# A change to a kernel

A Trainium2 kernel in Tile for eight cores. Each change is traced through the code before it is run; then its result is given, and at the end why.

## The inputs

From the reference program:

~~~python
D_MODEL = 2048
BATCH = 1
SEQ = 256
DEPTH = 1
CHUNK = 64
N_META = 16
ATT_HEADS = 16
ATT_HEAD_DIM = 128
ATT_WIDTH = ATT_HEADS * ATT_HEAD_DIM
CONV_WIDTH = D_MODEL
CONV_GROUPS = 16
CONV_K = 3
Q_BLOCK = 128
EPS = 1e-6
_IN_SIZES = (ATT_WIDTH, ATT_WIDTH, ATT_WIDTH, ATT_HEADS, ATT_WIDTH,
             CONV_WIDTH, CONV_WIDTH, CONV_WIDTH, CONV_WIDTH, D_MODEL, D_MODEL)
N_IN = 4 * ATT_WIDTH + ATT_HEADS + 4 * CONV_WIDTH + 2 * D_MODEL
kernel_name = "fox_shortconv_gated_hybrid_block"
_drawn_inputs = setup_float32
def setup_float32(seed: int = 0) -> dict:
    key = jax.random.key(0)
    ks = jax.random.split(key, 11)
    f32 = jnp.float32
    x = jax.random.normal(ks[0], (BATCH, SEQ, D_MODEL), f32)
    meta_tokens = jax.random.normal(ks[1], (N_META, D_MODEL), f32)
    norm_gain = 1.0 + 0.01 * jax.random.normal(ks[2], (DEPTH, D_MODEL), f32)
    w_in = jax.random.normal(ks[3], (DEPTH, D_MODEL, N_IN), f32) * D_MODEL ** -0.5
    b_f = (jnp.linspace(1.0, 6.0, ATT_HEADS, dtype=f32)[None, :]
           + 0.1 * jax.random.normal(ks[4], (DEPTH, ATT_HEADS), f32))
    conv_w = jax.random.normal(ks[5], (DEPTH, CONV_K, CONV_WIDTH), f32) * CONV_K ** -0.5
    w_att_o = jax.random.normal(ks[6], (DEPTH, ATT_WIDTH, D_MODEL), f32) * ATT_WIDTH ** -0.5
    w_conv_o = jax.random.normal(ks[7], (DEPTH, CONV_WIDTH, D_MODEL), f32) * CONV_WIDTH ** -0.5
    w_out = jax.random.normal(ks[8], (DEPTH, D_MODEL, D_MODEL), f32) * D_MODEL ** -0.5
    final_gain = 1.0 + 0.01 * jax.random.normal(ks[9], (D_MODEL,), f32)
    return {"x": x, "meta_tokens": meta_tokens, "norm_gain": norm_gain, "w_in": w_in,
            "b_f": b_f, "conv_w": conv_w, "w_att_o": w_att_o, "w_conv_o": w_conv_o,
            "w_out": w_out, "final_gain": final_gain}
def setup_float32(seed=0):
    import zlib
    import numpy as np
    out = dict(_drawn_inputs(seed))
    spreads = {}
    factors = {}
    for name, (base, spread) in spreads.items():
        noise = np.random.default_rng([zlib.crc32(name.encode()), seed]).standard_normal(out[name].shape)
        drawn = base * np.exp(spread * noise) if base else spread * noise
        out[name] = __import__('jax').numpy.asarray(drawn.astype(out[name].dtype))
    for name, factor in factors.items():
        out[name] = (out[name] * factor).astype(out[name].dtype)
    return out
def setup_inputs():
    return {k: jnp.asarray(v).astype(jnp.bfloat16) for k, v in setup_float32(0).items()}
~~~

## The kernel

This version passes the check below.

~~~python
import concourse.bass as bass
from concourse import mybir
from concourse.replica_groups import get_cc_xor_peer_info
from concourse.masks import make_causal_mask, make_identity, make_upper_triangular
AF = mybir.ActivationFunctionType
ALU = mybir.AluOpType
BF = mybir.dt.bfloat16
F32 = mybir.dt.float32
AX = mybir.AxisListType
D = 2048
KB = 16
NM = 16
L = 256
T = NM + L
EPS = 1e-6
OFF = dict(q=0, k=2048, v=4096, f=6144, z=6160, u=8208, gb=10256, gc=12304, zc=14352, ma=16400, mc=18448)
def input_shard_spec():
    r8 = ("core_a", "core_b", "hbm")
    return {
        "b_f": (None, r8),
        "conv_w": (None, None, r8),
        "w_att_o": (None, None, r8),
        "w_conv_o": (None, None, r8),
    }
def kernel(tc, ins, outs):
    nc = tc.nc
    out = outs[0]
    with (
        tc.sbuf_pool(name="const", bufs=1) as cp,
        tc.sbuf_pool(name="wts", bufs=1) as wp,
        tc.sbuf_pool(name="act", bufs=1) as ap_,
        tc.sbuf_pool(name="tmp", bufs=2) as tp,
        tc.tile_pool(name="dram", bufs=1, space=bass.MemoryType.DRAM) as dp,
        tc.psum_pool(name="psp", bufs=4) as psp,
        tc.psum_pool(name="psa", bufs=2) as psa,
        tc.psum_pool(name="pst", bufs=2) as pst,
    ):
        with tc.manual_schedule():
            _body(tc, nc, ins, out, cp, wp, ap_, tp, dp, psp, psa, pst)
def _body(tc, nc, ins, out, cp, wp, ap_, tp, dp, psp, psa, pst):
    ALL = [list(range(8))]
    PIECES = [(0, 128), (128, 64), (192, 64)]
    TOK = [(0, NM), (NM, 128), (NM + 128, 128)]
    x = ins["x"]
    xr = ap_.tile([128, 2, D], BF, name="xr")
    mr = ap_.tile([128, 2, 128], BF, name="mr")
    gc_rows = cp.tile([16, 128], BF, name="gc_rows")
    def load_x(eng, c):
        s = bass.ts(c, 512)
        eng.dma_start(out=xr[:, :, s], in_=x[0, :, s].rearrange("(t p) d -> p t d", p=128))
    load_x(nc.sync, 0)
    load_x(nc.sync, 1)
    nc.scalar.dma_start(out=gc_rows[:], in_=ins["norm_gain"][0].rearrange("(a b) -> a b", b=128))
    nc.scalar.preload_act_table_set("natural_log_exp_and_others")
    warm = cp.tile([128, 512], BF, name="warm", tag="sqjB")
    nc.vector.memset(warm[:], 0.0)
    wps = psa.tile([128, 512], F32, name="att")
    for i in range(7):
        nc.tensor.matmul(wps[:], lhsT=warm[:, 0:128], rhs=warm[:], start=True, stop=True)
    ident = cp.tile([128, 128], BF, name="ident")
    make_identity(nc, ident[:])
    for h in range(2):
        nc.gpsimd.dma_start(out=mr[:, h, :], in_=ins["meta_tokens"][:, bass.ts(h, 1024)].rearrange("t (k c) -> k t c", k=8))
    bfb = cp.tile([128, 2], BF, name="bfb")
    fgb = cp.tile([128, 128], BF, name="fgb")
    fgw = cp.tile([128, 256], BF, name="fgw")
    cw_rows = cp.tile([6, 128], BF, name="cw_rows")
    vs = [ap_.tile([128, 256], BF, name=f"v{i}") for i in range(3)]
    nc.gpsimd.memset(vs[0][:], 0.0)
    mm = cp.tile([128, 128], BF, name="mm")
    make_causal_mask(nc, mm[:], mask_val=-1e30)
    tri = cp.tile([128, T], BF, name="tri")
    nc.vector.memset(tri[:, 128:T], 1.0)
    make_upper_triangular(nc, tri[:, 0:128])
    msx = cp.tile([128, 3], F32, name="msx")
    nc.vector.memset(msx[:], 1.0)
    ssx = cp.tile([128, 2], F32, name="ssx")
    mhalf = cp.tile([128, 3], F32, name="mhalf")
    nc.vector.memset(mhalf[:], -0.5)
    epst = cp.tile([128, 1], F32, name="epst")
    nc.vector.memset(epst[:], EPS)
    fl = cp.tile([128, 3, 2], F32, name="fl")
    nc.vector.memset(fl[:], 0.0)
    nlp = cp.tile([128, 3, 128], BF, name="nlp")
    nc.vector.memset(nlp[:], 0.0)
    cb = cp.tile([128, T], BF, name="cb")
    nc.vector.memset(cb[:], 0.0)
    identf = cp.tile([128, 128], F32, name="identf")
    nc.vector.tensor_copy(out=identf[:], in_=ident[:])
    selv = cp.tile([128, 2], F32, name="selv")
    nc.vector.tensor_tensor(out=selv[:], in0=ident[:, 0:2], in1=ident[:, 32:34], op=ALU.add)
    nc.vector.tensor_tensor(out=selv[:], in0=selv[:], in1=ident[:, 64:66], op=ALU.add)
    sel = [cp.tile([128, 128], BF, name=f"sel{h}") for h in range(2)]
    for h in range(2):
        nc.vector.tensor_copy(out=sel[h][:], in_=selv[:, h : h + 1].to_broadcast([128, 128]))
    msel = cp.tile([128, NM], F32, name="msel")
    nc.vector.tensor_reduce(out=msel[:], in_=identf[:].rearrange("p (k t) -> p t k", k=8), op=ALU.add, axis=AX.X)
    onesb = cp.tile([128, 128], BF, name="onesb")
    nc.vector.memset(onesb[:], 1.0)
    pid = nc.sync.partition_id()
    W = {}
    win = ins["w_in"][0].rearrange("(k p) n -> p k n", p=128)
    issued = []
    def wdma(out_, in_):
        d = nc.sync.dma_start(out=out_, in_=in_)
        if len(issued) >= 3:
            tc.add_manual_dep(d.ins, issued[-3].ins.name, mybir.DependencyInfo(mybir.DependencyClass.Sync, mybir.DependencyReason.DATA), reason="weight stream depth")
        issued.append(d)
    def wtile(key, h):
        if key not in W:
            n = 258 if key == "v" else 256
            W[key] = [wp.tile([128, 8, n], BF, name=f"w_{key}{i}") for i in range(2)]
        return W[key][h]
    def load_w(key, h):
        t = wtile(key, h)
        wdma(t[:, :, 0:256], win[:, 8 * h : 8 * h + 8, bass.ds(pid * 256 + OFF[key], 256)])
        if key == "v":
            with nc.allow_non_contiguous_dma(reason="two forget columns"):
                wdma(t[:, :, 256:258], win[:, 8 * h : 8 * h + 8, bass.ds(pid * 2 + OFF["f"], 2)])
    def load_o(key, src):
        v = src[0].rearrange("(k p) n -> p k n", p=128)
        for h in range(2):
            wdma(wtile(key, h)[:], v[:, 8 * h : 8 * h + 8, :])
    for h in range(2):
        for key in ("q", "k"):
            load_w(key, h)
            if h == 0 and key == "q":
                load_x(nc.sync, 2)
                load_x(nc.sync, 3)
    nc.gpsimd.dma_start(out=bfb[:], in_=ins["b_f"][0:1, :].to_broadcast([128, 2]))
    for key in ("u", "v", "gc", "z", "gb", "zc", "ma", "mc"):
        for h in range(2):
            load_w(key, h)
        if key == "v":
            nc.gpsimd.dma_start(out=cw_rows[:], in_=ins["conv_w"][0].rearrange("j (a b) -> (j a) b", b=128))
    for h in range(2):
        wdma(fgw[:, bass.ts(h, 128)], ins["final_gain"][bass.ds(pid * 128 + 1024 * h, 128)].unsqueeze(0).to_broadcast([128, 128]))
        wdma(fgb[64 * h : 64 * h + 64, :], ins["final_gain"][bass.ds(pid * 128 + 1024 * h, 128)].unsqueeze(0).to_broadcast([64, 128]))
    load_o("ao", ins["w_att_o"])
    load_o("co", ins["w_conv_o"])
    vo = ins["w_out"][0].rearrange("(k p) n -> p k n", p=128)
    def load_wo(h, after=None):
        for g in range(2):
            wdma(wtile("wo", h)[:, :, bass.ts(g, 128)], vo[:, 8 * h : 8 * h + 8, bass.ds(pid * 128 + 1024 * g, 128)])
            if after is not None:
                tc.add_manual_dep(issued[-1].ins, after.ins.name, mybir.DependencyInfo(mybir.DependencyClass.Sync, mybir.DependencyReason.DATA), reason="exchange first")
    load_wo(0)
    xres0 = ap_.tile([128, 2, 128], BF, name="xres0")
    xres = ap_.tile([64, 2, 2, 128], BF, name="xres")
    xv = x[0].rearrange("(i t) (h c) -> t i h c", t=64, h=2)
    for g in range(2):
        nc.sync.dma_start(out=xres0[:, g, :], in_=x[0, 0:128, bass.ds(pid * 128 + 1024 * g, 128)])
        nc.sync.dma_start(out=xres[:, :, g, :], in_=xv[:, 2:4, g, bass.ds(pid * 128, 128)])
    def wk(key, kb):
        return W[key][kb // 8][:, kb % 8, :]
    gps = pst.tile([128, 16], BF, name="tr")
    nc.tensor.transpose(gps[:], gc_rows[:], ident[0:16, 0:16])
    gv = cp.tile([128, 16], F32, name="gv")
    nc.vector.tensor_copy(out=gv[:], in_=gps[:])
    hT = ap_.tile([128, KB, T], BF, name="hT")
    def meta_t():
        ps = pst.tile([128, 2, 128], BF, name="tr")
        for h in range(2):
            nc.tensor.transpose(ps[:, h, :], mr[:, h, :], ident[:])
        nc.vector.tensor_tensor(out=hT[:, :, 0:NM], in0=ps[:].rearrange("p h (k t) -> p (h k) t", k=8), in1=gv[:].unsqueeze(2).to_broadcast([128, KB, NM]), op=ALU.mult)
    def x_t(kp):
        pool, nm_ = (pst, "tr") if kp >= 2 else (psp, "proj")
        ps = pool.tile([128, 2, L], BF, name=nm_)
        for e in range(2):
            c = bass.ts(2 * kp + e, 128)
            nc.tensor.transpose(ps[:, e, 0:128], xr[:, 0, c], ident[:])
            nc.tensor.transpose(ps[:, e, 128:L], xr[:, 1, c], ident[:])
        if kp < 4:
            nc.tensor.matmul(wps[:, 0:128], lhsT=warm[:, 0:128], rhs=warm[:, 0:128], start=True, stop=True)
        if kp % 2 == 0:
            nc.vector.tensor_tensor(out=hT[:, 2 * kp : 2 * kp + 2, NM:T], in0=ps[:], in1=gv[:, 2 * kp : 2 * kp + 2].unsqueeze(2).to_broadcast([128, 2, L]), op=ALU.mult)
        else:
            for e in range(2):
                kb = 2 * kp + e
                if kb == 15:
                    nc.vector.tensor_scalar(out=hT[:, kb, NM:T], in0=ps[:, e, :], scalar1=gv[:, kb : kb + 1], scalar2=None, op0=ALU.mult)
                else:
                    nc.scalar.activation(hT[:, kb, NM:T], ps[:, e, :], AF.Copy, scale=gv[:, kb : kb + 1])
    for kp in range(4):
        if kp == 2:
            meta_t()
        x_t(kp)
    def proj(key, j, lo, n):
        ps = psp.tile([128, n], F32, name="proj")
        for kb in range(KB):
            nc.tensor.matmul(ps[:], lhsT=wk(key, kb)[:, bass.ts(j, 128)], rhs=hT[:, kb, lo : lo + n], start=(kb == 0), stop=(kb == KB - 1))
        return ps
    def f32t(n, nm):
        return tp.tile([128, n], F32, name=nm, tag="f32t", bufs=8)
    qk = [("q", 0, NM, L), ("q", 1, NM, L), ("k", 0, 0, T), ("k", 1, 0, T)]
    qkp = [psp.tile([128, n], F32, name="proj") for (_, _, _, n) in qk]
    bps = psa.tile([128, T], F32, name="att")
    def qk_half(h, i):
        (key, j, lo, n), ps = qk[i], qkp[i]
        for kb in range(8 * h, 8 * h + 8):
            nc.tensor.matmul(ps[:], lhsT=wk(key, kb)[:, bass.ts(j, 128)], rhs=hT[:, kb, lo : lo + n], start=(kb == 0), stop=(kb == KB - 1))
    qk_half(0, 0)
    x_t(4)
    x_t(5)
    qk_half(0, 1)
    x_t(6)
    x_t(7)
    junk_t = [cp.tile([128, D], BF, name="sqjA"), cp.tile([128, 256], BF, name="sqjC"), cp.tile([128, D], BF, name="sqjB")]
    ssp = cp.tile([128, 1], F32, name="ssp")
    mrf = mr[:].rearrange("p h c -> p (h c)")
    nc.vector.scalar_tensor_tensor(out=junk_t[1][:], in0=mrf, scalar=1.0, in1=mrf, op0=ALU.mult, op1=ALU.mult, accum_out=ssp[:])
    mps = psa.tile([NM, 1], F32, name="att")
    qk_half(0, 2)
    nc.tensor.matmul(mps[:], lhsT=msel[:], rhs=ssp[:], start=True, stop=True)
    qk_half(0, 3)
    qk_half(1, 0)
    qk_half(1, 1)
    dgh, dgl = {}, {}
    nc.scalar.activation(junk_t[0][:], xr[:, 0, :], AF.Square, accum_out=ssx[:, 0:1])
    nc.vector.scalar_tensor_tensor(out=junk_t[2][:], in0=xr[:, 1, :], scalar=1.0, in1=xr[:, 1, :], op0=ALU.mult, op1=ALU.mult, accum_out=ssx[:, 1:2])
    nc.vector.tensor_scalar(out=msx[0:NM, 0:1], in0=mps[:], scalar1=1.0 / D, scalar2=EPS, op0=ALU.mult, op1=ALU.add)
    nc.vector.tensor_scalar(out=msx[:, 1:3], in0=ssx[:], scalar1=1.0 / D, scalar2=EPS, op0=ALU.mult, op1=ALU.add)
    rsx = cp.tile([128, 3], F32, name="rsx")
    nc.gpsimd.tensor_tensor(out=rsx[:], in0=msx[:], in1=mhalf[:], op=ALU.pow)
    rs = {i: rsx[0 : TOK[i][1], i : i + 1] for i in range(3)}
    for i in (0, 1, 2):
        n = TOK[i][1]
        dgh[i] = cp.tile([n, n], BF, name=f"dgh{i}")
        nc.vector.tensor_scalar(out=dgh[i][:], in0=ident[0:n, 0:n], scalar1=rs[i], scalar2=None, op0=ALU.mult)
    for i in (0, 1, 2):
        n = TOK[i][1]
        dgl[i] = cp.tile([n, n], BF, name=f"dgl{i}")
        nc.vector.scalar_tensor_tensor(out=dgl[i][:], in0=ident[0:n, 0:n], scalar=rs[i], in1=dgh[i][:], op0=ALU.mult, op1=ALU.subtract)
    for b in range(3):
        o_, n_ = TOK[b]
        nc.tensor.matmul(bps[:, o_ : o_ + n_], lhsT=onesb[0:n_, :], rhs=dgh[b][:], start=True, stop=False)
        nc.tensor.matmul(bps[:, o_ : o_ + n_], lhsT=onesb[0:n_, :], rhs=dgl[b][:], start=False, stop=True)
    qk_half(1, 2)
    qk_half(1, 3)
    rsb = cp.tile([128, T], F32, name="rsb")
    nc.vector.tensor_copy(out=rsb[:], in_=bps[:])
    qT = ap_.tile([128, 2, L], BF, name="qT")
    kT = ap_.tile([128, 2, T], BF, name="kT")
    for j in range(2):
        nc.vector.scalar_tensor_tensor(out=qT[:, j, :], in0=qkp[j][:], scalar=128.0 ** -0.5, in1=rsb[:, NM:T], op0=ALU.mult, op1=ALU.mult)
    for j in range(2):
        nc.vector.tensor_tensor(out=kT[:, j, :], in0=qkp[2 + j][:], in1=rsb[:], op=ALU.mult)
    rsb2 = cp.tile([128, T], F32, name="rsb2")
    nc.vector.tensor_tensor(out=rsb2[:], in0=rsb[:], in1=rsb[:], op=ALU.mult)
    t1s = {}
    def conv_u(j):
        pu = proj("u", j, NM - 2, L + 2)
        t1s[j] = f32t(L + 2, "t1")
        nc.vector.tensor_tensor(out=t1s[j][:], in0=pu[:], in1=rsb2[:, NM - 2 : T], op=ALU.mult)
    conv_u(0)
    conv_u(1)
    for i in (0, 1, 2):
        o_, n = TOK[i]
        ps = psp.tile([128, 258], F32, name="proj")
        if i == 0:
            for kk in range(4):
                for g in range(4):
                    kb = 4 * g + kk
                    nc.tensor.matmul(ps[32 * g : 32 * g + NM, :], lhsT=hT[:, kb, 0:NM], rhs=wk("v", kb), start=(kk == 0), stop=(kk == 3))
            src = tp.tile([NM, 258], F32, name="vm", tag="f32t", bufs=8)
            nc.vector.tensor_copy(out=src[:], in_=ps[0:NM, :])
            for g in range(1, 4):
                nxt = tp.tile([NM, 258], F32, name="vm", tag="f32t", bufs=8)
                nc.vector.tensor_tensor(out=nxt[:], in0=ps[32 * g : 32 * g + NM, :], in1=src[:], op=ALU.add)
                src = nxt
        else:
            for kb in range(KB):
                nc.tensor.matmul(ps[:], lhsT=hT[:, kb, o_ : o_ + n], rhs=wk("v", kb), start=(kb == 0), stop=(kb == KB - 1))
            src = ps
        nc.vector.scalar_tensor_tensor(out=fl[0:n, i, :], in0=src[:, 256:258], scalar=rs[i], in1=bfb[0:n, :], op0=ALU.mult, op1=ALU.add)
        nc.scalar.activation(vs[i][0:n, :], src[:, 0:256], AF.Copy, scale=rs[i])
    ab = cp.tile([128, 6], F32, name="ab")
    flf = fl[:].rearrange("p a b -> p (a b)")
    nc.vector.scalar_tensor_tensor(out=ab[:], in0=flf, scalar=-1.0, in1=flf, op0=ALU.mult, op1=ALU.min)
    ex = cp.tile([128, 6], F32, name="ex")
    nc.scalar.activation(ex[:], ab[:], AF.Exp)
    lnv = cp.tile([128, 6], F32, name="lnv")
    nc.scalar.activation(lnv[:], ex[:], AF.Ln, bias=1.0)
    mx = cp.tile([128, 6], F32, name="mx")
    nc.vector.tensor_scalar(out=mx[:], in0=flf, scalar1=-1.0, scalar2=0.0, op0=ALU.mult, op1=ALU.max)
    nl = cp.tile([128, 3, 2], F32, name="nl")
    nc.vector.tensor_tensor(out=nl[:].rearrange("p a b -> p (a b)"), in0=mx[:], in1=lnv[:], op=ALU.add)
    for lo, hi, n in ((0, 1, NM), (1, 3, 128)):
        nc.vector.tensor_copy(out=nlp[0:n, lo:hi, 0:2], in_=nl[0:n, lo:hi, :])
        nc.vector.tensor_tensor(out=nlp[0:n, lo:hi, 32:34], in0=nl[0:n, lo:hi, :], in1=nlp[0:n, lo:hi, 0:2], op=ALU.subtract)
    a_mine = ap_.tile([128, 2, L], BF, name="a_mine")
    c_mine = ap_.tile([128, 2, L], BF, name="c_mine")
    a_all = ap_.tile([128, 8, 2, L], BF, name="a_all", tag="xr")
    c_all = ap_.tile([128, 8, 2, L], BF, name="c_all")
    m_mine = [ap_.tile([128, 2, n], BF, name=f"m_mine{i}") for i, (_, n) in enumerate(PIECES)]
    m_all = [wp.tile([128, 8, 2, n], BF, name=f"m_all{i}", tag=f"w_{('k0', 'k1', 'v0')[i]}") for i, (_, n) in enumerate(PIECES)]
    o_mine = [ap_.tile([128, 258 if i == 0 else 130], BF, name=f"o_mine{i}") for i in range(3)]
    o_all = [ap_.tile([128, 8, 258 if i == 0 else 130], BF, name=f"o_all{i}") for i in range(3)]
    for i in range(3):
        nc.gpsimd.memset(o_all[i][:], 0.0)
    with tc.collective(
        replica_groups=ALL,
        shared_outs=[a_all[:], c_all[:]] + [t[:] for t in m_all] + [t[:] for t in o_all],
        sems=8,
    ) as cc:
        def gather(slot, every, mine, pat):
            inc = cc.remote_dma_broadcast_einops(every, mine, remote_sem=cc.sems[slot], repeat=pat)
            cc.wait_inc(cc.sems[slot], inc, acquire=[every])
        cps = pst.tile([128, 6], BF, name="tr")
        nc.tensor.transpose(cps[:], cw_rows[:], ident[0:6, 0:6])
        cwv = cp.tile([128, 6], F32, name="cwv")
        nc.vector.tensor_copy(out=cwv[:], in_=cps[:])
        acc4 = {}
        cus = {}
        def conv_cu(j, pg):
            cu = f32t(L + 2, "cu")
            nc.vector.tensor_tensor(out=cu[:], in0=pg[:], in1=t1s[j][:], op=ALU.mult)
            cus[j] = cu
        def conv_taps(j):
            cu = cus[j]
            cw = [cwv[:, 2 * i + j : 2 * i + j + 1] for i in range(3)]
            a1 = f32t(L, "a1")
            nc.scalar.activation(a1[:], cu[:, 0:L], AF.Copy, scale=cw[0])
            a2 = f32t(L, "a2")
            nc.vector.scalar_tensor_tensor(out=a2[:], in0=cu[:, 1 : L + 1], scalar=cw[1], in1=a1[:], op0=ALU.mult, op1=ALU.add)
            a3 = f32t(L, "a3")
            nc.vector.scalar_tensor_tensor(out=a3[:], in0=cu[:, 2 : L + 2], scalar=cw[2], in1=a2[:], op0=ALU.mult, op1=ALU.add)
            acc4[j] = f32t(L, "a4")
            nc.gpsimd.tensor_tensor(out=acc4[j][:], in0=a3[:], in1=rsb[:, NM:T], op=ALU.mult)
        bias, sps, pns, sbs, nms, pes, sms = {}, {}, {}, {}, {}, {}, {}
        def att_cum():
            cum = pst.tile([128, T], F32, name="tr")
            for i in range(3):
                o_, n = TOK[i]
                nc.tensor.matmul(cum[:, o_:T], lhsT=nlp[:, i, :], rhs=tri[:, 0 : T - o_], start=(i == 0), stop=(i == 2))
            c0 = tp.tile([2, T], F32, name="c0", tag="f32t", bufs=8)
            nc.vector.tensor_copy(out=c0[:], in_=cum[32:34, :])
            c1 = tp.tile([2, T], F32, name="c1", tag="f32t", bufs=8)
            nc.vector.tensor_tensor(out=c1[:], in0=cum[0:2, :], in1=c0[:], op=ALU.add)
            nc.vector.tensor_copy(out=cb[0:2, :], in_=c1[:])
            c2 = tp.tile([2, T], F32, name="c2", tag="f32t", bufs=8)
            nc.vector.tensor_tensor(out=c2[:], in0=c1[:], in1=cb[0:2, :], op=ALU.subtract)
            nc.vector.tensor_copy(out=cb[32:34, :], in_=c2[:])
            nc.vector.tensor_tensor(out=cb[64:66, :], in0=c2[:], in1=cb[32:34, :], op=ALU.subtract)
        def att_s(h, qt):
            kn = NM + 128 * (qt + 1)
            s = psa.tile([128, T], F32, name="att")
            nc.tensor.matmul(s[:, 0:kn], lhsT=qT[:, h, bass.ts(qt, 128)], rhs=kT[:, h, 0:kn], start=True, stop=False)
            nc.tensor.matmul(s[:, 0:kn], lhsT=sel[h][:], rhs=cb[:, 0:kn], start=False, stop=False)
            nc.tensor.matmul(s[:, kn - 128 : kn], lhsT=ident[:], rhs=mm[:], start=False, stop=True)
            sps[h, qt] = s
        def att_sm1(h, qt):
            kn = NM + 128 * (qt + 1)
            s = sps[h, qt]
            nm = tp.tile([128, 1], F32, name="nm")
            nc.vector.tensor_reduce(out=nm[:], in_=s[:, 0:kn], op=ALU.max, axis=AX.X, negate=True)
            p = tp.tile([128, T], BF, name="p")
            sm = tp.tile([128, 1], F32, name="sm")
            nc.scalar.activation(p[:, 0:kn], s[:, 0:kn], AF.Exp, bias=nm[:], accum_out=sm[:])
            pes[h, qt], sms[h, qt] = p, sm
        def att_sm2(h, qt):
            kn = NM + 128 * (qt + 1)
            ri = tp.tile([128, 1], F32, name="ri")
            nc.vector.reciprocal(out=ri[:], in_=sms[h, qt][:])
            pn = ap_.tile([128, T], BF, name=f"pn{h}{qt}")
            nc.vector.tensor_scalar(out=pn[:, 0:kn], in0=pes[h, qt][:, 0:kn], scalar1=ri[:], scalar2=None, op0=ALU.mult)
            pns[h, qt] = pn
        pTs = {}
        def att_t(h, qt):
            nk = qt + 2
            tps = pst.tile([128, 3, 128], BF, name="tr")
            for i in range(nk):
                o_ = TOK[i][0]
                nc.tensor.transpose(tps[:, i, :], pns[h, qt][:, o_ : o_ + 128], ident[:])
            pT = tp.tile([128, 3, 128], BF, name="pT")
            nc.vector.tensor_copy(out=pT[:, 0:nk, :], in_=tps[:, 0:nk, :])
            pTs[h, qt] = pT
        def att_pv(h, gz):
            ops = psa.tile([128, 256], F32, name="att")
            for qt in range(2):
                for i in range(qt + 2):
                    nc.tensor.matmul(ops[:, bass.ts(qt, 128)], lhsT=vs[i][:, bass.ts(h, 128)], rhs=pTs[h, qt][:, i, :], start=(i == 0), stop=(i == qt + 1))
            nc.vector.tensor_tensor(out=a_mine[:, h, :], in0=ops[:], in1=gz[:], op=ALU.mult)
        def evac_z(ps):
            zs = f32t(L, "zs")
            nc.vector.tensor_tensor(out=zs[:], in0=ps[:], in1=rsb[:, NM:T], op=ALU.mult)
            return zs
        def silu(zs):
            sg = f32t(L, "sg")
            nc.scalar.activation(sg[:], zs[:], AF.Sigmoid)
            gz = f32t(L, "gz")
            nc.vector.tensor_tensor(out=gz[:], in0=zs[:], in1=sg[:], op=ALU.mult)
            return gz
        pg0 = proj("gc", 0, NM - 2, L + 2)
        att_cum()
        conv_cu(0, pg0)
        conv_taps(0)
        pg1 = proj("gc", 1, NM - 2, L + 2)
        conv_cu(1, pg1)
        pz0 = proj("z", 0, NM, L)
        att_s(0, 0)
        att_s(0, 1)
        att_sm1(0, 0)
        att_sm1(0, 1)
        conv_taps(1)
        zs0 = evac_z(pz0)
        att_sm2(0, 0)
        att_sm2(0, 1)
        pz1 = proj("z", 1, NM, L)
        att_s(1, 0)
        att_s(1, 1)
        att_sm1(1, 0)
        att_sm1(1, 1)
        zs1 = evac_z(pz1)
        pb0 = proj("gb", 0, NM, L)
        att_t(0, 0)
        att_t(0, 1)
        att_sm2(1, 0)
        att_sm2(1, 1)
        gz0 = silu(zs0)
        gz1 = silu(zs1)
        pb1 = proj("gb", 1, NM, L)
        att_t(1, 0)
        att_t(1, 1)
        att_pv(0, gz0)
        def conv_out(j, pb):
            o5 = f32t(L, "o5")
            nc.vector.tensor_tensor(out=o5[:], in0=pb[:], in1=acc4[j][:], op=ALU.mult)
            return o5
        o5 = [conv_out(0, pb0), conv_out(1, pb1)]
        cdone = []
        for j in range(2):
            pz = proj("zc", j, NM, L)
            if j == 0:
                att_pv(1, gz1)
                gather(0, a_all[:], a_mine[:], "R p j t -> S p R j t")
            gz = silu(evac_z(pz))
            cdone.append(nc.vector.tensor_tensor(out=c_mine[:, j, :], in0=o5[j][:], in1=gz[:], op=ALU.mult))
        gather(1, c_all[:], c_mine[:], "R p j t -> S p R j t")
        load_wo(1, cdone[1])
        sgm = {}
        sg_all = cp.tile([128, 4, L], F32, name="sg_all", tag="sqjA")
        for key in ("ma", "mc"):
            for j in range(2):
                zs = evac_z(proj(key, j, NM, L))
                sg = sg_all[:, 2 * (key == "mc") + j, :]
                nc.scalar.activation(sg, zs[:], AF.Sigmoid)
                sgm[key, j] = sg
        nc.scalar.preload_act_table_set("sqrt_and_others")
        def branch(key, every, j, o_, n):
            ps = psp.tile([128, n], F32, name="proj")
            for kb in range(KB):
                nc.tensor.matmul(ps[:], lhsT=wk(key, kb)[:, bass.ts(j, 128)], rhs=every[:, kb // 2, kb % 2, o_ : o_ + n], start=(kb == 0), stop=(kb == KB - 1))
            return ps
        def merge(i):
            o_, n = PIECES[i]
            yas = []
            for j in range(2):
                ya = branch("ao", a_all, j, o_, n)
                y1 = tp.tile([128, n], F32, name="y1", tag="y1", bufs=4)
                nc.vector.tensor_tensor(out=y1[:], in0=ya[:], in1=sgm["ma", j][:, o_ : o_ + n], op=ALU.mult)
                yas.append(y1)
            for j in range(2):
                yc = branch("co", c_all, j, o_, n)
                y2 = tp.tile([128, n], F32, name="y2", tag="y2")
                nc.vector.tensor_tensor(out=y2[:], in0=yc[:], in1=sgm["mc", j][:, o_ : o_ + n], op=ALU.mult)
                nc.vector.tensor_tensor(out=m_mine[i][:, j, :], in0=yas[j][:], in1=y2[:], op=ALU.add)
            gather(2 + i, m_all[i][:], m_mine[i][:], "R p j t -> S p R j t")
        def outp(i):
            w = 256 if i == 0 else 128
            ps = psp.tile([128, w], F32, name="proj")
            if i == 0:
                nc.tensor.matmul(ps[:], lhsT=ident[:], rhs=xres0[:].rearrange("p h c -> p (h c)"), start=True, stop=False)
                for kb in range(KB):
                    nc.tensor.matmul(ps[:], lhsT=m_all[0][:, kb // 2, kb % 2, :], rhs=wk("wo", kb), start=False, stop=(kb == KB - 1))
            else:
                for g in range(2):
                    nc.tensor.matmul(ps[64 * g : 64 * g + 64, :], lhsT=ident[0:64, 0:64], rhs=xres[:, i - 1, g, :], start=True, stop=False)
                for kb in range(KB):
                    for g in range(2):
                        nc.tensor.matmul(ps[64 * g : 64 * g + 64, :], lhsT=m_all[i][:, kb // 2, kb % 2, :], rhs=wk("wo", kb)[:, bass.ts(g, 128)], start=False, stop=(kb == KB - 1))
            junk = tp.tile([128, w], F32, name="rj", tag="rj")
            sso = tp.tile([128, 1], F32, name="sso")
            nc.scalar.activation(junk[:], ps[:], AF.Square, accum_out=sso[:])
            nc.vector.tensor_tensor(out=o_mine[i][:, 0:w], in0=ps[:], in1=(fgw if i == 0 else fgb)[:], op=ALU.mult)
            nc.vector.tensor_copy(out=o_mine[i][:, w : w + 1], in_=sso[:])
            nc.vector.tensor_tensor(out=o_mine[i][:, w + 1 : w + 2], in0=sso[:], in1=o_mine[i][:, w : w + 1], op=ALU.subtract)
            nc.scalar.activation(o_all[i][:, 0, :], o_mine[i][:], AF.Copy)
        def send_out():
            for arm in tc.SwitchCoreId([mybir.EngineType.Pool]):
                rank = arm.logical % 8
                base = arm.logical - rank
                total = 0
                for r in range(1, 8):
                    total += bin(get_cc_xor_peer_info(base + r, r, node_id_4=arm.node_id_4).peer_dma_mask).count("1")
                for i in range(3):
                    if rank:
                        to = get_cc_xor_peer_info(arm.logical, rank, node_id_4=arm.node_id_4)
                        cc.remote_dma(o_all[i][:, rank, :], o_mine[i][:], remote_sem=cc.sems[5 + i], pid=to.peer_pid, routing_id=to.peer_routing_id, dma_engine_mask=to.peer_dma_mask)
                    else:
                        cc.wait_inc(cc.sems[5 + i], total, acquire=[o_all[i][:]])
        sqs = {}
        def norm_a(i):
            st = tp.tile([128, 1], F32, name="st")
            if i == 0:
                nc.vector.tensor_reduce(out=st[:], in_=o_all[0][:, :, 256:258], op=ALU.add, axis=AX.XY)
            else:
                sj = tp.tile([128, 8, 2], F32, name="sj")
                for g in range(2):
                    hs = slice(64 * g, 64 * g + 64)
                    nc.vector.scalar_tensor_tensor(out=sj[hs, :, :], in0=o_all[i][0:64, :, 128:130], scalar=1.0, in1=o_all[i][64:128, :, 128:130], op0=ALU.mult, op1=ALU.add, accum_out=st[hs, :])
            sqs[i] = tp.tile([128, 1], F32, name="fsq")
            nc.scalar.activation(sqs[i][:], st[:], AF.Sqrt, scale=1.0 / D, bias=epst[:])
        def norm_b(i):
            o_, n = PIECES[i]
            rf = tp.tile([128, 1], F32, name="rf")
            nc.vector.reciprocal(out=rf[:], in_=sqs[i][:])
            if i == 0:
                fo = ap_.tile([128, 2, 8, 128], BF, name="fo0", tag="xr")
                for g in range(2):
                    nc.vector.tensor_scalar(out=fo[:, g, :, :], in0=o_all[0][:, :, bass.ts(g, 128)], scalar1=rf[:], scalar2=None, op0=ALU.mult)
                nc.sync.dma_start(out=out[0, 0:128, :], in_=fo[:].rearrange("p h r c -> p (h r c)"))
            else:
                fo = wp.tile([128, 8, 128], BF, name=f"fo{i}", tag=f"w_{('q0', 'q1', 'u0')[i]}")
                nc.vector.tensor_scalar(out=fo[:], in0=o_all[i][:, :, 0:128], scalar1=rf[:], scalar2=None, op0=ALU.mult)
                nc.sync.dma_start(out=out[0, o_ : o_ + n, :].rearrange("t (h c) -> h t c", h=2), in_=fo[:].rearrange("p r c -> p (r c)"))
        merge(0)
        merge(1)
        merge(2)
        outp(0)
        outp(1)
        outp(2)
        send_out()
        norm_a(0)
        norm_b(0)
        norm_a(1)
        norm_b(1)
        norm_a(2)
        norm_b(2)
~~~

## The check

Each version is built for the chip and then run in the instruction-level simulator with its race detector on. The run must end, and the outputs must be finite and agree with the reference within bounds. A version can fail by a data race, a semaphore race, a deadlock, NaN or inf, wrong values, a read of memory that it has not written, or a refusal by the build. The simulator fills memory that was never written with NaN and refuses most reads of bytes that still belong to an earlier tile. Tile gives a tile its slot at its first write; tiles of one tag take their slots in the order in which the code first writes them, while other ready work may be reordered; a deadlock over slots is found when the kernel is built.

## Change 1, to the kernel above

~~~diff
--- before.py
+++ after.py
@@ -49,18 +49,17 @@
         s = bass.ts(c, 512)
         eng.dma_start(out=xr[:, :, s], in_=x[0, :, s].rearrange("(t p) d -> p t d", p=128))
     load_x(nc.sync, 0)
-    load_x(nc.sync, 1)
+    for c in range(1, 4):
+        load_x(nc.sync, c)
     nc.scalar.dma_start(out=gc_rows[:], in_=ins["norm_gain"][0].rearrange("(a b) -> a b", b=128))
     nc.scalar.preload_act_table_set("natural_log_exp_and_others")
     warm = cp.tile([128, 512], BF, name="warm", tag="sqjB")
     nc.vector.memset(warm[:], 0.0)
     wps = psa.tile([128, 512], F32, name="att")
-    for i in range(7):
+    for i in range(5):
         nc.tensor.matmul(wps[:], lhsT=warm[:, 0:128], rhs=warm[:], start=True, stop=True)
     ident = cp.tile([128, 128], BF, name="ident")
     make_identity(nc, ident[:])
-    for h in range(2):
-        nc.gpsimd.dma_start(out=mr[:, h, :], in_=ins["meta_tokens"][:, bass.ts(h, 1024)].rearrange("t (k c) -> k t c", k=8))
     bfb = cp.tile([128, 2], BF, name="bfb")
     fgb = cp.tile([128, 128], BF, name="fgb")
     fgw = cp.tile([128, 256], BF, name="fgw")
@@ -71,6 +70,8 @@
     make_causal_mask(nc, mm[:], mask_val=-1e30)
     tri = cp.tile([128, T], BF, name="tri")
     nc.vector.memset(tri[:, 128:T], 1.0)
+    for h in range(2):
+        nc.gpsimd.dma_start(out=mr[:, h, :], in_=ins["meta_tokens"][:, bass.ts(h, 1024)].rearrange("t (k c) -> k t c", k=8))
     make_upper_triangular(nc, tri[:, 0:128])
     msx = cp.tile([128, 3], F32, name="msx")
     nc.vector.memset(msx[:], 1.0)
@@ -121,12 +122,14 @@
         v = src[0].rearrange("(k p) n -> p k n", p=128)
         for h in range(2):
             wdma(wtile(key, h)[:], v[:, 8 * h : 8 * h + 8, :])
-    for h in range(2):
-        for key in ("q", "k"):
-            load_w(key, h)
-            if h == 0 and key == "q":
-                load_x(nc.sync, 2)
-                load_x(nc.sync, 3)
+    for key in ("q", "k"):
+        t = wtile(key, 0)
+        for e in range(2):
+            es = bass.ts(e, 4)
+            d = nc.sync.dma_start(out=t[:, es, :], in_=win[:, es, bass.ds(pid * 256 + OFF[key], 256)])
+        issued.append(d)
+    for key in ("q", "k"):
+        load_w(key, 1)
     nc.gpsimd.dma_start(out=bfb[:], in_=ins["b_f"][0:1, :].to_broadcast([128, 2]))
     for key in ("u", "v", "gc", "z", "gb", "zc", "ma", "mc"):
         for h in range(2):
@@ -164,13 +167,13 @@
             nc.tensor.transpose(ps[:, h, :], mr[:, h, :], ident[:])
         nc.vector.tensor_tensor(out=hT[:, :, 0:NM], in0=ps[:].rearrange("p h (k t) -> p (h k) t", k=8), in1=gv[:].unsqueeze(2).to_broadcast([128, KB, NM]), op=ALU.mult)
     def x_t(kp):
-        pool, nm_ = (pst, "tr") if kp >= 2 else (psp, "proj")
+        pool, nm_ = (pst, "tr") if kp >= 4 else (psp, "proj")
         ps = pool.tile([128, 2, L], BF, name=nm_)
         for e in range(2):
             c = bass.ts(2 * kp + e, 128)
             nc.tensor.transpose(ps[:, e, 0:128], xr[:, 0, c], ident[:])
             nc.tensor.transpose(ps[:, e, 128:L], xr[:, 1, c], ident[:])
-        if kp < 4:
+        if kp < 6:
             nc.tensor.matmul(wps[:, 0:128], lhsT=warm[:, 0:128], rhs=warm[:, 0:128], start=True, stop=True)
         if kp % 2 == 0:
             nc.vector.tensor_tensor(out=hT[:, 2 * kp : 2 * kp + 2, NM:T], in0=ps[:], in1=gv[:, 2 * kp : 2 * kp + 2].unsqueeze(2).to_broadcast([128, 2, L]), op=ALU.mult)
@@ -181,10 +184,10 @@
                     nc.vector.tensor_scalar(out=hT[:, kb, NM:T], in0=ps[:, e, :], scalar1=gv[:, kb : kb + 1], scalar2=None, op0=ALU.mult)
                 else:
                     nc.scalar.activation(hT[:, kb, NM:T], ps[:, e, :], AF.Copy, scale=gv[:, kb : kb + 1])
-    for kp in range(4):
-        if kp == 2:
+    for kp in range(8):
+        x_t(kp)
+        if kp == 5:
             meta_t()
-        x_t(kp)
     def proj(key, j, lo, n):
         ps = psp.tile([128, n], F32, name="proj")
         for kb in range(KB):
@@ -195,26 +198,23 @@
     qk = [("q", 0, NM, L), ("q", 1, NM, L), ("k", 0, 0, T), ("k", 1, 0, T)]
     qkp = [psp.tile([128, n], F32, name="proj") for (_, _, _, n) in qk]
     bps = psa.tile([128, T], F32, name="att")
-    def qk_half(h, i):
+    def qk_part(i, lo_, hi_):
         (key, j, lo, n), ps = qk[i], qkp[i]
-        for kb in range(8 * h, 8 * h + 8):
+        for kb in range(lo_, hi_):
             nc.tensor.matmul(ps[:], lhsT=wk(key, kb)[:, bass.ts(j, 128)], rhs=hT[:, kb, lo : lo + n], start=(kb == 0), stop=(kb == KB - 1))
-    qk_half(0, 0)
-    x_t(4)
-    x_t(5)
-    qk_half(0, 1)
-    x_t(6)
-    x_t(7)
+    for i0 in (0, 2):
+        for lo_ in (0, 4):
+            for i in (i0, i0 + 1):
+                qk_part(i, lo_, lo_ + 4)
+    qk_part(0, 8, 16)
     junk_t = [cp.tile([128, D], BF, name="sqjA"), cp.tile([128, 256], BF, name="sqjC"), cp.tile([128, D], BF, name="sqjB")]
     ssp = cp.tile([128, 1], F32, name="ssp")
     mrf = mr[:].rearrange("p h c -> p (h c)")
     nc.vector.scalar_tensor_tensor(out=junk_t[1][:], in0=mrf, scalar=1.0, in1=mrf, op0=ALU.mult, op1=ALU.mult, accum_out=ssp[:])
     mps = psa.tile([NM, 1], F32, name="att")
-    qk_half(0, 2)
     nc.tensor.matmul(mps[:], lhsT=msel[:], rhs=ssp[:], start=True, stop=True)
-    qk_half(0, 3)
-    qk_half(1, 0)
-    qk_half(1, 1)
+    qk_part(1, 8, 16)
+    qk_part(2, 8, 16)
     dgh, dgl = {}, {}
     nc.scalar.activation(junk_t[0][:], xr[:, 0, :], AF.Square, accum_out=ssx[:, 0:1])
     nc.vector.scalar_tensor_tensor(out=junk_t[2][:], in0=xr[:, 1, :], scalar=1.0, in1=xr[:, 1, :], op0=ALU.mult, op1=ALU.mult, accum_out=ssx[:, 1:2])
@@ -235,8 +235,7 @@
         o_, n_ = TOK[b]
         nc.tensor.matmul(bps[:, o_ : o_ + n_], lhsT=onesb[0:n_, :], rhs=dgh[b][:], start=True, stop=False)
         nc.tensor.matmul(bps[:, o_ : o_ + n_], lhsT=onesb[0:n_, :], rhs=dgl[b][:], start=False, stop=True)
-    qk_half(1, 2)
-    qk_half(1, 3)
+    qk_part(3, 8, 16)
     rsb = cp.tile([128, T], F32, name="rsb")
     nc.vector.tensor_copy(out=rsb[:], in_=bps[:])
     qT = ap_.tile([128, 2, L], BF, name="qT")
@@ -466,7 +465,7 @@
                 nc.vector.tensor_tensor(out=y2[:], in0=yc[:], in1=sgm["mc", j][:, o_ : o_ + n], op=ALU.mult)
                 nc.vector.tensor_tensor(out=m_mine[i][:, j, :], in0=yas[j][:], in1=y2[:], op=ALU.add)
             gather(2 + i, m_all[i][:], m_mine[i][:], "R p j t -> S p R j t")
-        def outp(i):
+        def outp_mm(i):
             w = 256 if i == 0 else 128
             ps = psp.tile([128, w], F32, name="proj")
             if i == 0:
@@ -479,21 +478,27 @@
                 for kb in range(KB):
                     for g in range(2):
                         nc.tensor.matmul(ps[64 * g : 64 * g + 64, :], lhsT=m_all[i][:, kb // 2, kb % 2, :], rhs=wk("wo", kb)[:, bass.ts(g, 128)], start=False, stop=(kb == KB - 1))
+            return ps
+        def outp_evac(i, ps):
+            w = 256 if i == 0 else 128
             junk = tp.tile([128, w], F32, name="rj", tag="rj")
             sso = tp.tile([128, 1], F32, name="sso")
             nc.scalar.activation(junk[:], ps[:], AF.Square, accum_out=sso[:])
             nc.vector.tensor_tensor(out=o_mine[i][:, 0:w], in0=ps[:], in1=(fgw if i == 0 else fgb)[:], op=ALU.mult)
             nc.vector.tensor_copy(out=o_mine[i][:, w : w + 1], in_=sso[:])
             nc.vector.tensor_tensor(out=o_mine[i][:, w + 1 : w + 2], in0=sso[:], in1=o_mine[i][:, w : w + 1], op=ALU.subtract)
+        def outp(i):
+            outp_evac(i, outp_mm(i))
+        def keep_own(i):
             nc.scalar.activation(o_all[i][:, 0, :], o_mine[i][:], AF.Copy)
-        def send_out():
+        def send_out(which):
             for arm in tc.SwitchCoreId([mybir.EngineType.Pool]):
                 rank = arm.logical % 8
                 base = arm.logical - rank
                 total = 0
                 for r in range(1, 8):
                     total += bin(get_cc_xor_peer_info(base + r, r, node_id_4=arm.node_id_4).peer_dma_mask).count("1")
-                for i in range(3):
+                for i in which:
                     if rank:
                         to = get_cc_xor_peer_info(arm.logical, rank, node_id_4=arm.node_id_4)
                         cc.remote_dma(o_all[i][:, rank, :], o_mine[i][:], remote_sem=cc.sems[5 + i], pid=to.peer_pid, routing_id=to.peer_routing_id, dma_engine_mask=to.peer_dma_mask)
@@ -511,29 +516,42 @@
                     nc.vector.scalar_tensor_tensor(out=sj[hs, :, :], in0=o_all[i][0:64, :, 128:130], scalar=1.0, in1=o_all[i][64:128, :, 128:130], op0=ALU.mult, op1=ALU.add, accum_out=st[hs, :])
             sqs[i] = tp.tile([128, 1], F32, name="fsq")
             nc.scalar.activation(sqs[i][:], st[:], AF.Sqrt, scale=1.0 / D, bias=epst[:])
+        fos, rfs = {}, {}
+        def norm_r(i):
+            rfs[i] = tp.tile([128, 1], F32, name="rf")
+            nc.vector.reciprocal(out=rfs[i][:], in_=sqs[i][:])
+        def norm_0(g):
+            if not fos:
+                fos[0] = ap_.tile([128, 2, 8, 128], BF, name="fo0", tag="xr")
+            o_, i_ = fos[0][:, g, :, :], o_all[0][:, :, bass.ts(g, 128)]
+            if g == 0:
+                nc.scalar.activation(o_, i_, AF.Copy, scale=rfs[0][:])
+            else:
+                nc.vector.tensor_scalar(out=o_, in0=i_, scalar1=rfs[0][:], scalar2=None, op0=ALU.mult)
+            nc.sync.dma_start(out=out[0, 0:128, bass.ts(g, 1024)], in_=o_.rearrange("p r c -> p (r c)"))
         def norm_b(i):
             o_, n = PIECES[i]
-            rf = tp.tile([128, 1], F32, name="rf")
-            nc.vector.reciprocal(out=rf[:], in_=sqs[i][:])
-            if i == 0:
-                fo = ap_.tile([128, 2, 8, 128], BF, name="fo0", tag="xr")
-                for g in range(2):
-                    nc.vector.tensor_scalar(out=fo[:, g, :, :], in0=o_all[0][:, :, bass.ts(g, 128)], scalar1=rf[:], scalar2=None, op0=ALU.mult)
-                nc.sync.dma_start(out=out[0, 0:128, :], in_=fo[:].rearrange("p h r c -> p (h r c)"))
-            else:
-                fo = wp.tile([128, 8, 128], BF, name=f"fo{i}", tag=f"w_{('q0', 'q1', 'u0')[i]}")
-                nc.vector.tensor_scalar(out=fo[:], in0=o_all[i][:, :, 0:128], scalar1=rf[:], scalar2=None, op0=ALU.mult)
-                nc.sync.dma_start(out=out[0, o_ : o_ + n, :].rearrange("t (h c) -> h t c", h=2), in_=fo[:].rearrange("p r c -> p (r c)"))
+            norm_r(i)
+            fo = wp.tile([128, 8, 128], BF, name=f"fo{i}", tag=f"w_{('q0', 'q1', 'u0')[i]}")
+            nc.vector.tensor_scalar(out=fo[:], in0=o_all[i][:, :, 0:128], scalar1=rfs[i][:], scalar2=None, op0=ALU.mult)
+            nc.sync.dma_start(out=out[0, o_ : o_ + n, :].rearrange("t (h c) -> h t c", h=2), in_=fo[:].rearrange("p r c -> p (r c)"))
         merge(0)
         merge(1)
         merge(2)
         outp(0)
         outp(1)
-        outp(2)
-        send_out()
+        keep_own(0)
+        ps2 = outp_mm(2)
+        send_out((0, 1))
         norm_a(0)
-        norm_b(0)
+        norm_r(0)
+        outp_evac(2, ps2)
+        send_out((2,))
+        keep_own(1)
+        norm_0(1)
+        norm_0(0)
         norm_a(1)
+        keep_own(2)
         norm_b(1)
         norm_a(2)
         norm_b(2)
~~~

### Trace

1. The hunks in order.
- All four `load_x` calls go first on sync. Warm-up matmuls into `wps` drop from 7 to 5.
- The `mr` DMAs, on the gpsimd queue, move below the `tri` memset in the code.
- `q0`/`k0` load as two four-block halves each, outside `wdma`; only the second half of each enters `issued`. `load_w(key, 1)` follows.
- `x_t`: kp 0..3 take tag `proj`, 4..7 take `tr`; the filler matmul into `wps` runs for kp < 6. All eight run first, with `meta_t` after kp 5.
- `qk_half` becomes `qk_part(i, lo_, hi_)` with a new order.
- `outp` splits into `outp_mm` and `outp_evac`; the copy into `o_all[i][:, 0, :]` becomes `keep_own`.
- `send_out(which)` runs as (0,1), then (2,), using `cc.sems[5..7]`.
- `norm_b(0)` becomes `norm_r(0)` and `norm_0(g)`, one half on ScalarE and two output DMAs. The tail is reordered.

2. Loads. Is every byte of `xr` written? `for c in range(1, 4)` plus c=0 gives columns 0..511, 512..1023, 1024..1535 and 1536..2047. For `q0`, `bass.ts(e, 4)` gives blocks 0..3 and 4..7 of a `[128, 8, 256]` tile, with the same slice on `win`. `load_w(key, 1)` covers blocks 8..15. `W["q"]` and `W["k"]` exist through `wtile(key, 0)`. Complete.

3. `issued` holds two entries at `load_w("q", 1)`, so `len(issued) >= 3` is false there; it holds three at `load_w("k", 1)`, hence `issued[-3]` = q0's second half. For u0 it is k0's second half. Every dependency points at an earlier DMA, so no cycle arises. Unlisted first halves are still tracked as writers of the weight tile.

4. `mr`: the DMAs now follow `make_causal_mask` on Pool. Readers are `meta_t` and the square sum through `mrf`, both later in the code. `make_upper_triangular` still follows the `tri` memset, and the DMA touches neither `tri` nor `mm`. Closed by the tile dependency on `mr`.

5. Can `proj` slots lock up? First writes of `proj` are x_t 0,1,2,3, then qkp 0,1,2,3. The pool has 4 slots. Each x_t tile is released after its evacuation: Vector for kp 0 and 2, ScalarE for kp 1 and 3. These need only `xr`, `ident` and `gv`. `qk_part(0,0,4)` first writes qkp[0] after x_t(0) has released its slot, and likewise through qkp[3]. `conv_u(0)` takes the next slot once qkp[0] is read into `qT`, which is coded before it. No cycle.

6. `tr`, 2 slots: gps, x4, x5, meta, x6, x7, then `cps`. Here gps is read by the `gv` copy before anything else. x5 goes to ScalarE, x4 and x6 to Vector, and x7 to ScalarE then Vector. Each evacuation stands in the code before the tile two places later needs the slot. `meta_t`'s tile is `[128, 2, 128]` BF, 512 B, one bank. No lock.

7. `att`, 2 slots: first writes wps, mps, bps. The last `wps` access is now in x_t(5), which precedes `mps` and `bps` on PE. bps takes the slot of `wps`, whose accessors are only earlier matmuls. `warm` shares tag `sqjB` with `junk_t[2]`; the last read of `warm` is also in x_t(5), before the `junk_t[2]` write. The extra fillers therefore extend both lifetimes without crossing the next user.

8. Does the accumulation order break a group? For i0=0: (0: kb 0..3), (1: 0..3), (0: 4..7), (1: 4..7). For i0=2 the same on 2 and 3. Later come 8..15 of 0, 1, 2, 3. The four groups are open together, but each qkp tile is at most 272×4 = 1088 B and lies in its own bank. The Trainium skill's PSUM page says a first matmul's flag clears bits in the bank it writes only, so interleaved groups in different banks are independent. `start` falls only at kb=0 and `stop` only at kb=15. Between them, `mps` and `bps` write other slots. The sum is whole.

9. `hT`: k groups read columns 0..271, of which 0..15 come from `meta_t`, coded after x_t(5) and before any `qk_part`. All eight x_t precede the projections, so no block is read unwritten.

10. Tail roles. With `rank = arm.logical % 8`, ranks 1..7 send into slot `rank` with a xor-by-rank peer, which is rank 0; rank 0 waits for `total`. First call: arms handle i=0 and 1, semaphores 5 and 6. Second: i=2, semaphore 7. Each semaphore is still waited on once, with the same total and the same senders. No semaphore serves two waits.

11. Can the split hang? A peer sends 0 and 1 once `o_mine[0]` and `o_mine[1]` exist, written by `outp(0)` and `outp(1)`. Its `send_out((2,))` needs `outp_evac(2)`; there `norm_a(0)` reads the peer's local `o_all[0]` without a remote wait. On rank 0, Pool waits on 5 and 6; `norm_a(0)` waits behind it, then `outp_evac(2)`, then the wait on 7. No peer needs anything from rank 0 after merge(2)'s gather, which precedes both calls. No cycle.

12. Is slot 0 of `o_all` present before each norm? `keep_own(0)` precedes `norm_a(0)`. `keep_own(1)` follows the acquire of `o_all[1]` and precedes `norm_a(1)`. `keep_own(2)` precedes `norm_a(2)`. Could peers' data collide with the later copies? Peers write slots 1..7, the copy writes slot 0: disjoint bytes. On a sending core the remote slice is `rank` ≥ 1, and `o_mine` is only read by both the copy and the send. Slots 1..7 on non-root cores hold the early memset zeros. The moved copies stay ordered.

13. `ps2`: the third output tile in `proj` after outputs 0 and 1, with 4 slots; it is evacuated by `outp_evac(2)` after `norm_a(0)`, and no later `proj` tile exists. `rj` and `sso` have two slots; their third use follows `outp_evac(0)`. `rf`: tiles 0 and 1 live; the third is first written in `norm_b(2)` after both `norm_0` halves. `st` and `fsq` tiles are consumed before their third uses.

14. `norm_0`: g=1 on Vector, g=0 on ScalarE, writing disjoint halves of `fos[0]`, 1024 columns each. `rfs[0]` is a `[128, 1]` F32 scale, a pointer operand ScalarE accepts, and Copy appears in every table set. The Trainium skill's ScalarE page states that filler functions such as copy are in each set. Input is SBUF `[128, 8, 128]`. The output slice `bass.ts(g, 1024)` matches the earlier (h r c) order. `fos[0]` takes the `xr` tag after `a_all`'s last reader in merge(2). `norm_b(1)` and `norm_b(2)` keep their tags and shapes.

15. Weighing: no place yields a certain fault. The riskiest new access is `keep_own(1)` writing `o_all[1]` after its acquire; the disjoint slot 0 and the tile dependency into `norm_a(1)` close it. The forecast is that the version passes, with residual risk in how the two core switches and late local writes to a shared output are tracked.

Verdict before the run: it passes the check (chance of passing: 86 in 100).

### Result

The version passed the check.

## Why change 1 passed

A near version read memory that it had not written, or went out of bounds:

~~~text
concourse.bass_interp.WorkerFailure: Worker process crashed during simulation: 2 (exit code 1), 5 (exit code 1), 6 (exit code 1), 7 (exit code 1), 8 (exit code 1)
Worker 2 raised RuntimeError: Attempt to read data for sbuf tensor o_mine2_564 (id: 101) accessed memory that's uninitialized
(The other workers' errors are in this exception's `raised`, and on stderr.)
~~~

From that version to this one:

~~~diff
--- before.py
+++ after.py
@@ -492,5 +492,5 @@
         def keep_own(i):
             nc.scalar.activation(o_all[i][:, 0, :], o_mine[i][:], AF.Copy)
-        def send_out():
+        def send_out(which):
             for arm in tc.SwitchCoreId([mybir.EngineType.Pool]):
                 rank = arm.logical % 8
@@ -499,5 +499,5 @@
                 for r in range(1, 8):
                     total += bin(get_cc_xor_peer_info(base + r, r, node_id_4=arm.node_id_4).peer_dma_mask).count("1")
-                for i in range(3):
+                for i in which:
                     if rank:
                         to = get_cc_xor_peer_info(arm.logical, rank, node_id_4=arm.node_id_4)
@@ -543,8 +543,9 @@
         keep_own(0)
         ps2 = outp_mm(2)
-        send_out()
+        send_out((0, 1))
         norm_a(0)
         norm_r(0)
         outp_evac(2, ps2)
+        send_out((2,))
         keep_own(1)
         norm_0(1)
~~~

The riskiest place is the send of `o_mine[2]`. The change splits `outp`, so `ps2 = outp_mm(2)` only fills PSUM; `o_mine[2]` is first written in `outp_evac(2, ps2)`. On ranks 1 to 7 `cc.remote_dma(o_all[i][:, rank, :], o_mine[i][:], ...)` reads it. A tile dependency runs from an earlier write in the code to a later read, so the send must be coded after the evacuation. `send_out((0, 1))` touches only pieces already evacuated by `outp(0)` and `outp(1)`; `send_out((2,))` stands after `outp_evac(2, ps2)`.

The near version had one `send_out()` with `for i in range(3):` before `outp_evac(2, ps2)`. Its message names exactly that buffer: "Attempt to read data for sbuf tensor o_mine2_564" that is "uninitialized". The message does not name the reading instruction, but the remote send of piece 2 is the only read of `o_mine[2]` coded before `outp_evac(2, ps2)`: `keep_own(2)` stands after it. In the first kernel `outp(2)` before `send_out()` gave the same protection.

On rank 0 the split leaves each of semaphores 5, 6 and 7 announced once with the same `total`. `wait_inc` holds later uses of the acquired `o_all[i]`, so `norm_a(i)` and `keep_own(1)`, `keep_own(2)` are ordered after the arrivals.

The trace in hindsight. Step 11 decided it with "Its `send_out((2,))` needs `outp_evac(2)`", which is the order the near version lacked. Step 15 nevertheless ranks `keep_own(1)` as the riskiest access; the near version's run points to the `o_mine[2]` send.

Step 11 is false in "Pool waits on 5 and 6": the announcement runs nothing on Pool; later accesses to the acquired `o_all[0]` and `o_all[1]` wait for those counts, so `norm_a(0)` waits through `o_all[0]`. The same holds for its "then the wait on 7", which later uses of `o_all[2]` carry. Its conclusion of no cycle stands.

The result settles, for the simulator, the residual doubt of step 15 about two core switches and late local writes to `o_all`. How a chip behaves here was not run.

To carry over. When a function that both computes and writes a send buffer is split, check that each remote send of that buffer is still coded after the half that writes it, for every index its loop covers.
